# A change to a kernel

A Trainium2 kernel in raw Bass. Each change is traced through the code before it is run; then its result is given, and at the end why.

## The inputs

From the reference program:

~~~python
D_MODEL = 1024
BATCH = 1
SEQ = 256
DEPTH = 1
DEC_BATCH = 1
DEC_SEQ = 64
PAST_LEN = 128
CHUNK = 64
SSM_HEADS = 16
SSM_HEAD_DIM = 64
D_SSM = SSM_HEADS * SSM_HEAD_DIM
SSM_GROUPS = 2
D_STATE = 128
CONV_W = 4
D_CONV = D_SSM + 2 * SSM_GROUPS * D_STATE
SSD_CHUNK = CHUNK
ATT_HEADS = 8
ATT_HEAD_DIM = 64
D_ATT = ATT_HEADS * ATT_HEAD_DIM
LEFT_CHUNKS = 8
ATT_LEFT = LEFT_CHUNKS * CHUNK
BAND = ATT_LEFT + CHUNK
REL_CLIP = 128
ATT_SCALE = ATT_HEAD_DIM ** -0.5
D_MIX = D_SSM + D_ATT
D_IN_PROJ = D_SSM + D_CONV + SSM_HEADS + 3 * D_ATT
N_EXPERTS = 32
TOP_K = 4
D_FF = D_MODEL
SWIGLU_ALPHA = 1.702
SWIGLU_LIMIT = 7.0
MOE_BLOCK = 128
EPS = 1e-5
kernel_name = "hybrid_ssd_chunkattn_moe_stream_step"
_drawn_inputs = setup_inputs
def setup_inputs(seed: int = 0) -> dict:
    key = jax.random.key(seed)
    ks = jax.random.split(key, 25)
    f32 = jnp.float32
    nrm = lambda k, shape, s: jax.random.normal(k, shape, f32) * s
    att_rows = min(ATT_LEFT, PAST_LEN)
    dt0 = jnp.exp(jax.random.uniform(ks[10], (DEPTH, SSM_HEADS), f32, math.log(1e-3), math.log(1e-1)))
    return {
        'x_prompt': nrm(ks[0], (BATCH, SEQ, D_MODEL), 1.0),
        'x_sample': nrm(ks[1], (DEC_BATCH, DEC_SEQ, D_MODEL), 1.0),
        'cache_k': nrm(ks[2], (DEPTH, DEC_BATCH, att_rows, ATT_HEADS, ATT_HEAD_DIM), 1.0),
        'cache_v': nrm(ks[3], (DEPTH, DEC_BATCH, att_rows, ATT_HEADS, ATT_HEAD_DIM), 1.0),
        'state_conv': nrm(ks[4], (DEPTH, DEC_BATCH, CONV_W - 1, D_CONV), 1.0),
        'state_ssm': nrm(ks[5], (DEPTH, DEC_BATCH, SSM_HEADS, SSM_HEAD_DIM, D_STATE), 0.1),
        'norm_mix_g': 1.0 + nrm(ks[6], (DEPTH, D_MODEL), 0.02),
        'w_in': nrm(ks[7], (DEPTH, D_MODEL, D_IN_PROJ), D_MODEL ** -0.5),
        'conv_w': nrm(ks[8], (DEPTH, CONV_W, D_CONV), CONV_W ** -0.5),
        'conv_b': nrm(ks[9], (DEPTH, D_CONV), 0.02),
        'dt_bias': dt0 + jnp.log(-jnp.expm1(-dt0)),
        'a_log': jnp.log(jax.random.uniform(ks[11], (DEPTH, SSM_HEADS), f32, 1.0, 16.0)),
        'd_skip': 1.0 + nrm(ks[12], (DEPTH, SSM_HEADS), 0.1),
        'ssm_norm_g': 1.0 + nrm(ks[13], (DEPTH, D_SSM), 0.02),
        'att_norm_g': 1.0 + nrm(ks[14], (DEPTH, D_ATT), 0.02),
        'rel_bias_table': nrm(ks[15], (DEPTH, ATT_HEADS, 2 * REL_CLIP + 1), 0.1),
        'w_out': nrm(ks[16], (DEPTH, D_MIX, D_MODEL), D_MIX ** -0.5),
        'norm_ffn_g': 1.0 + nrm(ks[17], (DEPTH, D_MODEL), 0.02),
        'w_router': nrm(ks[18], (DEPTH, D_MODEL, N_EXPERTS), D_MODEL ** -0.5),
        'b_router': nrm(ks[19], (DEPTH, N_EXPERTS), 0.01),
        'w_gate_up': nrm(ks[20], (DEPTH, N_EXPERTS, D_MODEL, 2 * D_FF), D_MODEL ** -0.5),
        'b_gate_up': nrm(ks[21], (DEPTH, N_EXPERTS, 2 * D_FF), 0.02),
        'w_down': nrm(ks[22], (DEPTH, N_EXPERTS, D_FF, D_MODEL), D_FF ** -0.5),
        'b_down': nrm(ks[23], (DEPTH, N_EXPERTS, D_MODEL), 0.02),
        'norm_final_g': 1.0 + nrm(ks[24], (D_MODEL,), 0.02),
    }
def setup_inputs(seed=0):
    import zlib
    import numpy as np
    out = dict(_drawn_inputs(seed))
    spreads = {}
    factors = {'b_gate_up': 6.84, 'b_down': 7.736, 'norm_final_g': 2.837}
    for name, (base, spread) in spreads.items():
        noise = np.random.default_rng([zlib.crc32(name.encode()), seed]).standard_normal(out[name].shape)
        drawn = base * np.exp(spread * noise) if base else spread * noise
        out[name] = jnp.asarray(drawn.astype(out[name].dtype))
    for name, factor in factors.items():
        out[name] = (out[name] * factor).astype(out[name].dtype)
    return out
~~~

## The kernel

This version passes the check below. Parts that the changes do not touch are left out, as marked.

~~~python
import numpy as np
import concourse.bass as bass
from concourse import mybir
from contextlib import ExitStack
D = 1024
SP, SS = 256, 64
HEADS, P_HEAD, NSTATE, GROUPS = 16, 64, 128, 2
D_SSM = HEADS * P_HEAD
D_CONV = D_SSM + 2 * GROUPS * NSTATE
TAPS = 4
AH, AD = 8, 64
D_ATT = AH * AD
D_MIX = D_SSM + D_ATT
# ... lines 14 to 20 left out
ROWS = [128, 128, 64]
NT = 3
HCOL = [0, 128, 259]
HC = 323
# ... lines 25 to 29 left out
MT = D_MIX // 128
SLOTS, SLOT = 6, 4096
FRONT_SLOTS = 5
CAP = 64
HALF = 512
C_Z, C_XBC, C_DT = 0, D_SSM, D_SSM + D_CONV
C_Q = C_DT + HEADS
W_IN_CHUNKS = [C_XBC, C_XBC + 512, C_XBC + 1024, C_Z, C_Z + 512, C_Q, C_Q + 512, C_Q + 1024]
N_IN, N_OUT = len(W_IN_CHUNKS), 3
FRONT = N_IN + N_OUT
GU_CHUNKS, DN_CHUNKS = 4, 2
EXPERT_SLOT = (1, 2, 3, 4, 0, 5)
N_GAIN, N_HEAD, N_LATE = 6, 6, 4
# ... lines 43 to 49 stand in the diff
def build(nc, x_prompt, x_sample, cache_k, cache_v, state_conv, state_ssm,
          norm_mix_g, w_in, conv_w, conv_b, dt_bias, a_log, d_skip, ssm_norm_g,
          att_norm_g, rel_bias_table, w_out, norm_ffn_g, w_router, b_router,
          w_gate_up, b_gate_up, w_down, b_down, norm_final_g,
          y_prompt, y_sample, k_prompt, v_prompt, conv_prompt, ssm_prompt,
          k_sample, v_sample, conv_sample, ssm_sample):
    f32, i32, u32, f32r, bf16 = (mybir.dt.float32, mybir.dt.int32, mybir.dt.uint32, mybir.dt.float32r,
                                 mybir.dt.bfloat16)
    ALU = mybir.AluOpType
    ACT = mybir.ActivationFunctionType
    X = mybir.AxisListType.X
    ctx = ExitStack()
    with ctx:
# ... lines 63 to 68 left out
        r2 = sb("r2", [128, 2584])
# ... lines 70 to 72 left out
        r6 = sb("r6", [128, 4096])
# ... lines 74 to 80 left out
        before = sb("before", [1, NE], i32)
# ... lines 82 to 94 left out
        sel = sb("sel", [128, CAP], bf16)
        pm = sb("pm", [128, NT, 128], bf16)
        spare = sb("spare", [128, 1440])
        b_gu3 = sb("b_gu3", [128, 2 * D], bf16)
        yy2 = sb("yy2", [128, 2, HALF], f32r)
        def view(region, at, *dims):
            n = int(np.prod(dims))
            v = region[:, at:at + n]
            if len(dims) == 2:
                return v.rearrange("p (a b) -> p a b", b=dims[1])
            if len(dims) == 3:
                return v.rearrange("p (a b c) -> p a b c", b=dims[1], c=dims[2])
            return v
# ... lines 108 to 114 stand in the diff
        mixS = late_slot[:, 0:8 * TC].rearrange("p (k n) -> p k n", n=TC)
        mixA = late_slot[:, 8 * TC:12 * TC].rearrange("p (k n) -> p k n", n=TC)
        s_out = (late_slot[:, 2560:3584].rearrange("p (c n) -> p c n", n=NSTATE), view(r2, 1536, 8, NSTATE))
        pad = view(r3, 0, CT, HC + 3)
        xs = view(r3, 0, NT, D)
        bt = view(r3, 3072, NT, 256)
        xn = view(r3, 0, NT, D)
        ot = xn[:, :, 0:D_ATT]
        praw = r4[0:88, 0:128]
        conv = view(r4, 0, CT, HC)
        qk = view(r4, 0, 8, HC)
        eq = r4[:, 0:NT * TOPK * NE].rearrange("p (t k e) -> p t k e", k=TOPK, e=NE)
        hst = view(r5, 0, D_SSM)
        hst_s = view(r5, 1024, D_SSM)
        acc = view(r5, 2048, 8, P_HEAD)
        vt = view(e1, 0, NT, D_ATT)
        ck = view(e2, 0, D_ATT)
        cv = view(e2, 512, D_ATT)
        ckT = view(e2, 1024, 4, PAST)
        sq = ck
        hraw = view(r6, 0, D_CONV)
        tab = r6[0:AH, 1536:1536 + NREL]
        ext = r6[0:AH, 1800:2183]
        iota_i = r6[:, 2200:2201 + TC].bitcast(i32)
        pidx_i = r6[:, 2199:2200].bitcast(i32)
        bias = view(r6, 0, AH, 256)
        sc = view(r6, 2048, 4, 256)
        pT = view(r6, 3072, 8, 128)
        scratch = view(r6, 3072, D)
        dau = view(r6, 0, 8, 128)
        ee2 = (view(r6, 1024, 8, 128), view(e3, 0, 8, 128))
        xdt2 = (view(r6, 2048, 8, P_HEAD), view(e3, 1024, 8, P_HEAD))
        xw2 = (view(r6, 2560, 8, P_HEAD), view(e3, 1536, 8, P_HEAD))
        yo = view(r6, 3072, 8, P_HEAD)
        gm = view(r6, 3584, GROUPS, 128)
        hfT = (view(r6, 0, KD, 128), view(r6, 1024, KD, 128), view(r6, 2048, KD, SS))
        squares = view(r2, 0, D)
        xe = view(r6, 0, HALF)
        xt = view(r6, 512, 4, 2, CAP)
        ug = view(r6, 1024, HALF)
        sg = view(r6, 1536, HALF)
        uu = view(r6, 2048, HALF)
        ac = view(r6, 2560, HALF)
        at = view(r6, 3072, 4, 2, CAP)
# ... lines 159 to 167 left out
        gates4 = view(r6, 3584, NT, 4, NE)
# ... lines 169 to 181 left out
        xrest = view(r2, 1536, D)
        gfin = view(r2, 512, D)
        lgp = (view(r2, 1024, 128), view(r2, 1152, 128), view(r2, 1280, SS))
        chosen01 = view(r2, 1408, NE)
# ... lines 186 to 208 left out
        dt = sb("dt", [128, NT, HEADS])
        dA = sb("dA", [128, NT, HEADS])
        edec = sb("edec", [128, NT, 48])
        stat = sb("stat", [128, 24])
        mx = sb("mx", [128, 4])
        sm = sb("sm", [128, 4])
        rs = sb("rs", [128, 4])
        m8 = sb("m8", [128, NT, 8])
        i8 = sb("i8", [128, NT, 8], u32)
        ps4 = sb("ps4", [128, NT])
        pidx = sb("pidx", [128, 1])
        PS = ctx.enter_context(nc.psum_tensor("PS", [128, 8, 512], f32))
# ... lines 221 to 227 stand in the diff
            xt_mm xt_ev gu_mm gate_mm gs_used gs_used1 gs_used2 ds_used g_ready sig_ready glu_ready up_ready act_ready
            comb_mm o_ev c_ready at_mm at_ev d_mm yy_ready turns_ready turns_mm order_ready bej_ready bej_mm b_hi brow_ready yyl_ready sel_ready rows_in up_in
            gates_ready gates_mm hi_ready mid_ready rest_ready xb_ready pcur_ready gates_held sqrt4 fin_ready y_out
            vchain achain pchain""".split()
        s = {n: sem(n) for n in names}
        x_in = [sem(f"x_in{t}") for t in range(NT)]
        xres_in = [sem(f"xres_in{t}") for t in range(NT)]
        w_full = [sem(f"w_full{i}") for i in range(SLOTS)]
        block = ctx.enter_context(nc.Block())
        def bank(b, rows=128):
            return PS[0:rows, b, :]
        def bc(ap, *shape):
# ... lines 240 to 247 left out
        def _(sp):
            def load(slot, k, src):
                sp.dma_start(ring[:, slot, :].rearrange("p (k n) -> p k n", k=k), src).then_inc(w_full[slot], 16)
            def wait_used(i):
                if i < 3:
                    sp.wait_ge(s["proj_mm"], 4 * i + 4)
                elif i < 5:
                    sp.wait_ge(s["proj_mm"], 12 + NT * (i - 2))
                elif i < N_IN:
                    sp.wait_ge(s["lane_mm"], (LANE_Q, LANE_K, LANE_V)[i - 5])
                elif i < N_IN + 2:
                    sp.wait_ge(s["out_mm"], SSD_PARTS)
                else:
                    sp.wait_ge(s["out_mm"], OUT_PARTS)
            for t in range(2):
                sp.dma_start(x[:, t, :], x_prompt[0, 128 * t:128 * t + 128, :]).then_inc(x_in[t], 16)
            sp.dma_start(x[0:SS, 2, :], x_sample[0, :, :]).then_inc(x_in[2], 16)
# ... lines 265 to 280 left out
            for c in range(GU_CHUNKS + DN_CHUNKS):
# ... lines 282 to 284 left out
                if c == 1:
                    sp.wait_ge(s["ext_out"], 17)
                    sp.wait_ge(s["seg_mm"], 6)
                    sp.wait_ge(s["y_mm"], 5)
                    for q in range(4):
                        sp.dma_start(bias[:, 2 * q:2 * q + 2, :], bass.AP(
                            table_d, head_of(q // 2, 2 * (q % 2)) * 383, [[1, 128], [2 * 383, 2], [1, 256]]))\
                            .then_inc(s["bias_in"], 16)
            sp.wait_ge(s["order_ready"], 1)
            used = ["gs_used", "gs_used1", "gs_used2", "gu_mm", "ds_used", "d_mm"]
            with sp.Fori(1, NE) as n:
                e = sp.value_load(order[0:1, bass.ds(n, 1)], min_val=0, max_val=NE - 1)
                first = sp.value_load(before[0:1, bass.ds(n, 1)], min_val=1, max_val=MAX_BLOCKS)
                for c in range(GU_CHUNKS + DN_CHUNKS):
                    sp.wait_ge(s[used[c]], first)
                    load_expert(e, c)
            for t in range(2):
                sp.wait_ge(s["fin_ready"], t + 1)
                sp.dma_start(y_prompt[0, 128 * t:128 * t + 128, :], xn[:, t, :]).then_inc(s["y_out"], 16)
# ... lines 304 to 310 stand in the diff
        def _(pool):
            g = nc.gpsimd
            npc = [0]
            def step(ins):
                npc[0] += 1
                ins.then_inc(s["pchain"], 1)
                pool.wait_ge(s["pchain"], npc[0])
            for m in (upper, lower, ident, ones):
                step(g.memset(m[:, :], 0.0 if m is ident else 1.0))
            step(g.affine_select(out=ident[:, :], in_=ident[:, :], compare_op=ALU.not_equal, fill=1.0,
                                 base=0, pattern=[[-1, 128]], channel_multiplier=1))
            step(g.affine_select(out=upper[:, :], in_=upper[:, :], compare_op=ALU.is_ge, fill=0.0,
# ... lines 323 to 344 left out
            pool.wait_ge(s["cso_ready"], 3)
            pool.dma_start(conv_prompt[0, 0], cso[0:3, :]).then_inc(s["cso_out"], 16)
            pool.dma_start(conv_sample[0, 0], cso[3:6, :]).then_inc(s["cso_out"], 16)
            def state_out(n, dst):
                if n == 0:
                    pool.wait_ge(s["lane_ev"], LANE_STATE)
# ... lines 351 to 353 left out
            def residual(t):
                pool.wait_ge(s["sqrt2"], t + 1)
                if t < 2:
                    pool.wait_ge(s["lane_mm"], LANE_MIX[t])
                else:
                    pool.wait_ge(s["turn_mm"], 1)
                src = x_prompt[0, 128 * t:128 * t + 128, :] if t < 2 else x_sample[0, :, :]
                pool.dma_start(x[0:ROWS[t], t, :], src).then_inc(xres_in[t], 16)
            def bias_rows(m, arrived):
                for part in PART_ROWS:
                    pool.dma_start(b_gu[part:part + NE, m, :], b_gate_up[0][:, D * m:D * m + D]).then_inc(arrived, 16)
            residual(0)
            state_out(0, ssm_prompt)
            bias_rows(0, s["rows_in"])
            residual(1)
# ... lines 369 to 378 stand in the diff
            for c in range(4):
                pool.dma_start(b_dn[32 * c:32 * c + 32], b_down[0][:, 512 * (c // 2):512 * (c // 2) + 512])\
                    .then_inc(s["up_in"], 16)
            residual(2)
            pool.wait_ge(s["sout_out"], 2 * 16)
            for m in range(2):
                raw, parts = b_gu[:, m, :], b_gu3[:, D * m:D * m + D]
                pool.wait_ge(s["b_hi"], 2 * m + 1)
                step(g.memset(parts[NE:2 * NE], 0.0))
                for low in PART_ROWS[1:]:
                    step(g.tensor_tensor(raw[low:128], raw[low:128], parts[low:128], ALU.subtract))
                    last = g.tensor_copy(parts[low:128], raw[low:128])
                    if low < PART_ROWS[-1]:
# ... lines 392 to 400 stand in the diff
        def _(act):
            a = nc.scalar
            ac_n = [0]
            def step(ins):
                ac_n[0] += 1
                ins.then_inc(s["achain"], 1)
                act.wait_ge(s["achain"], ac_n[0])
            def gain(dst, src):
                act.dma_start(dst, src).then_inc(s["gain_in"], 16)
            def head(dst, src):
                act.dma_start(dst, src).then_inc(s["head_in"], 16)
            for at0, src in ((0, norm_mix_g[0]), (8, norm_ffn_g[0]), (16, ssm_norm_g[0]), (24, att_norm_g[0]), (28, conv_b[0])):
# ... lines 413 to 433 left out
            def copy_rows(dst, t, cols, b, func=ACT.Copy):
# ... lines 435 to 440 left out
            for c in range(CT):
                act.wait_ge(s["proj_mm"], c + 1)
                a.activation(pad[:, c, 3:3 + HC], PS[:, c % 4, 0:HC], ACT.Copy).then_inc(s["proj_ev"], 1)
# ... lines 444 to 447 left out
            act.wait_ge(s["dtc_ready"], 1)
            step(a.activation(alog[:, :], alog[:, :], ACT.Exp))
            step(a.activation(dtt[:, :, :], dta[:, :, :], ACT.Exp, scale=-1.0))
            a.activation(dtt[:, :, :], dtt[:, :, :], ACT.Ln, bias=1.0).then_inc(s["ln_done"], 1)
            for h in range(2):
                for t in range(NT):
                    n = CT + NT * h + t
                    act.wait_ge(s["proj_mm"], n + 1)
                    copy_rows(z, t, slice(512 * h, 512 * h + 512), n % 4, ACT.Silu).then_inc(s["proj_ev"], 1)
            g = [0]
            def lane():
                g[0] += 1
                act.wait_ge(s["lane_mm"], g[0])
                return lane_bank(g[0] - 1)
            def feature_out(c):
                a.activation(qk[:, c, :], PS[:, lane(), 0:HC], ACT.Copy).then_inc(s["lane_ev"], 1)
# ... lines 464 to 470 stand in the diff
            def mixed_out(t, q):
                b = lane()
                for c in range(4):
                    last = mixed(t, 4 * q + c, b, 128 * c)
                last.then_inc(s["lane_ev"], 1)
            def state_rows(n, q, b):
                return a.activation(s_out[n][:, 4 * q:4 * q + 4, :], bank(b).rearrange("p (k n) -> p k n", k=4), ACT.Copy)
            def decays(t):
                rows = ROWS[t]
                act.wait_ge(s["gt_mm"], t + 1)
                a.activation(edec[0:rows, t, 0:32], PS[0:rows, 0, 0:32], ACT.Exp)
                a.activation(edec[:, t, 32:48], PS[:, 0, 32:48], ACT.Exp).then_inc(s["ed_ready"], 1)
            def segments_exp(i):
                rows = ROWS[i // 2]
                act.wait_ge(s["seg_mm"], i + 1)
                if i > 1:
                    act.wait_ge(s["y_mm"], i - 1)
                a.activation(ee2[i % 2][0:rows, :, 0:rows], seg_ps(PS, rows), ACT.Exp).then_inc(s["seg_exp"], 1)
# ... lines 489 to 529 left out
            norm_ssd(0)
            act.wait_ge(s["cso_out"], 2 * 16)
            mixed_out(0, 0)
            mixed_out(0, 1)
            feature_out(7)
            decays(2)
            segments_exp(4)
            values_out(0)
            values_out(1)
            segments_exp(5)
            values_out(2)
            for q in range(2):
                state_rows(0, q, lane()).then_inc(s["lane_ev"], 1)
            mixed_out(1, 0)
            mixed_out(1, 1)
            norm_ssd(1)
            for t in range(NT):
                keys_out(t)
            norm_ssd(2)
            for q in range(2):
                act.wait_ge(s["hst_mm"], q + 1)
                state_rows(1, q, 4 + q).then_inc(s["hst_ev"], 1)
            exponents(0)
            act.wait_ge(s["rec2"], 1)
            for q in range(2):
                a.activation(z[0:SS, 2, 512 * q:512 * q + 512], z[0:SS, 2, 512 * q:512 * q + 512], ACT.Identity,
                             scale=stat[0:SS, 18 + q:19 + q]).then_inc(s["mixn"], 1)
            exponents(1)
            act.wait_ge(s["cso_out"], 2 * 16)
            act.wait_ge(s["turn_mm"], 1)
            for k in range(8):
                last = mixed(2, k, 6, 64 * k)
            last.then_inc(s["mixS_ready"], 1)
            act.wait_ge(s["rows_in"], 3 * 16)
            a.activation(b_gu3[:, 0:D], b_gu[:, 0, :], ACT.Copy).then_inc(s["b_hi"], 1)
            exponents(2)
            act.wait_ge(s["up_in"], 7 * 16)
            a.activation(yy2[:, 0, :], b_dn, ACT.Copy).then_inc(s["b_hi"], 1)
            a.activation(b_gu3[:, D:2 * D], b_gu[:, 1, :], ACT.Copy).then_inc(s["b_hi"], 1)
            norm_att(0)
            exponents(3)
            act.wait_ge(s["sout_out"], 16)
            attended_out(0)
            exponents(4)
# ... lines 574 to 580 stand in the diff
                step(a.activation(squares[0:rows], x[0:rows, t, :], ACT.Square, accum_out=stat[0:rows, t:t + 1]))
                a.activation(stat[0:rows, 3 + t:4 + t], stat[0:rows, t:t + 1], ACT.Sqrt,
                             scale=1.0 / D, bias=stat[0:rows, 10:11]).then_inc(s["sqrt3"], 1)
            def high_parts(t):
                act.wait_ge(s["xn_ready"], t + 1)
                a.activation(xb[t][0:ROWS[t], 0, :], xn[0:ROWS[t], t, :], ACT.Copy).then_inc(s["hi_ready"], 1)
            def middle_parts(t):
                act.wait_ge(s["rest_ready"], t + 1)
                a.activation(middle_part(t), remainder(t), ACT.Copy).then_inc(s["mid_ready"], 1)
            def normalised_rows(t):
                rows = ROWS[t]
                act.wait_ge(s["rstd_ready"], t + 1)
                a.activation(xn[0:rows, t, :], x[0:rows, t, :], ACT.Identity, scale=stat[0:rows, 6 + t:7 + t])\
                    .then_inc(s["xn_ready"], 1)
            def half_turned(t):
                rows = ROWS[t]
                act.wait_ge(s["hf_mm"], 2 * t + 2)
                a.activation(hfT[t][:, 4:8, :], PS[:, hf_banks(t)[1], :].rearrange("p (k n) -> p k n", k=4)[:, :, 0:rows],
                             ACT.Copy).then_inc(s["hf_act"], 1)
            mean_square(0)
            half_turned(0)
            norm_att(2)
            normalised_rows(0)
            mean_square(1)
            half_turned(1)
# ... lines 606 to 611 stand in the diff
            a.activation(expo[:, :, :], expo[:, :, :], ACT.Exp).then_inc(s["pv_ready"], 1)
            for free in ("at_ev", "yy_ready"):
                act.sem_inc(s[free], 1)
            act.wait_ge(s["xe_mm"], 1)
            a.activation(xe, bank(3), ACT.Copy).then_inc(s["xe_ev"], 1)
            act.wait_ge(s["gates_mm"], 1)
            a.activation(place[:, 0:TC], PS[:, 4, 0:TC], ACT.Copy).then_inc(s["c_ready"], 1)
            def expert_pass(b):
                act.wait_ge(s["g_ready"], b + 1)
                a.activation(sg, ug, ACT.Sigmoid, scale=ALPHA).then_inc(s["sig_ready"], 1)
                act.wait_ge(s["ct_mm"], b + 1)
                act.wait_ge(s["comb_mm"], 6 * b + 6)
# ... lines 624 to 629 stand in the diff
                a.activation(yy2[:, 0, :], bank(2), ACT.Copy).then_inc(s["yy_ready"], 1)
            expert_pass(0)
            for t in range(NT):
                middle_parts(t)
            act.wait_ge(s["route_ready"], 1)
            total = act.value_load(blocks[0:1, 0:1], min_val=NE, max_val=MAX_BLOCKS)
            with act.Fori(1, total) as b:
                expert_pass(b)
            a.activation(stat[:, 11:12], stat[:, 10:11], ACT.Sqrt)
            for t in range(NT):
                act.wait_ge(s["o_ev"], 6 * total + 2 * t + 4)
                step(a.activation(r6[0:ROWS[t], 0:D], x[0:ROWS[t], t, :], ACT.Square,
                                  accum_out=stat[0:ROWS[t], t:t + 1]))
# ... lines 643 to 645 left out
        def _(dve):
# ... lines 647 to 666 left out
            for i in range(6):
                t, h, rows = i // 2, i % 2, ROWS[i // 2]
                dve.wait_ge(s["hT_mm"], i + 1)
                v.tensor_tensor(hT[:, 4 * h:4 * h + 4, HCOL[t]:HCOL[t] + rows],
# ... lines 671 to 690 left out
            v.tensor_copy(cst[:, :, 3:6], pad[:, :, HC:HC + 3]).then_inc(s["cst_ready"], 1)
            dve.wait_ge(s["cst_ready"], 1)
# ... lines 693 to 704 left out
            v.tensor_tensor(dta[:, :, :], dA[:, :, :], dt[:, :, :], ALU.max).then_inc(s["dtc_ready"], 1)
# ... lines 706 to 709 left out
            dve.wait_ge(s["ln_done"], 1)
# ... lines 711 to 725 left out
            def segments(i):
                t, gg, rows = i // 2, i % 2, ROWS[i // 2]
                v.tensor_tensor(dau[0:rows, :, 0:rows], bc(dA[0:rows, t, 8 * gg:8 * gg + 8].unsqueeze(2), rows, 8, rows),
                                bc(upper[0:rows, 0:rows].unsqueeze(1), rows, 8, rows), ALU.mult)\
                    .then_inc(s["dau_ready"], 1)
            def operands(i):
# ... lines 732 to 745 left out
                if i < 5:
                    dve.wait_ge(s["seg_mm"], i + 1)
                    segments(i + 1)
                dve.wait_ge(s["seg_exp"], i + 1)
# ... lines 750 to 779 left out
            for i in range(3):
                dve.wait_ge(s["cst_mm"], i + 1)
                v.tensor_copy(cso[0:6, 512 * i:512 * i + 512], PS[0:6, 5 + i, :]).then_inc(s["cso_ready"], 1)
# ... lines 783 to 1019 left out
            step(v.tensor_tensor(few[0:1], upto[0:1], by_turn[0:1, 0, 0:NE], ALU.subtract))
            step(v.tensor_copy(before[:, :], few[0:1]))
            step(v.tensor_copy(order[:, :], by_turn[0:1, 1, 0:NE]))
            dve.sem_inc(s["order_ready"], 1)
            step(v.tensor_tensor(few, by_turn[:, 1, 1:NE + 1], by_turn[:, 1, 0:NE], ALU.subtract))
            step(v.tensor_scalar(done[:, 0, :], upto, pidx[:, 0:1], None, ALU.is_le))
            step(v.tensor_tensor(done[:, 1, :], done[:, 0, :], by_turn[:, 0, 0:NE], ALU.mult))
            step(v.tensor_tensor(done[:, 2, :], done[:, 0, :], few, ALU.mult))
            step(v.tensor_reduce(bej[:, :], done, axis=X, op=ALU.add))
            v.tensor_tensor(bej[:, 1:2], pidx[:, :], bej[:, 1:2], ALU.subtract).then_inc(s["bej_ready"], 1)
            one_hots(0)
            step(v.tensor_copy(blocks[:, :], upto[0:1, NE - 1:NE]))
            dve.wait_ge(s["pv_ready"], 1)
# ... lines 1033 to 1038 stand in the diff
            step(v.tensor_scalar(turn_of[:, :], PS[0:1, 3, 0:128], float(NE - 1), None, ALU.min))
            step(v.tensor_scalar(place_of[:, :], PS[0:1, 3, 128:256], 0.0, None, ALU.max))
            v.tensor_copy(expert_of[:, :], PS[0:1, 3, 256:384]).then_inc(s["route_ready"], 1)
            dve.wait_ge(s["gates_ready"], 1)
            step(v.tensor_copy(pg[:, :, NT:2 * NT].rearrange("p e t -> p t e"), gates4[:, :, 0, :]))
            dve.wait_ge(s["route_ready"], 1)
            dve.sem_inc(s["o_ev"], 2)
            dve.wait_ge(s["c_ready"], 1)
            for low in (NE, 3 * NE):
                v.tensor_tensor(place[low:low + NE, 0:TC], PS[low:low + NE, 4, 0:TC],
                                place[low:low + NE, 0:TC].bitcast(f32), ALU.subtract).then_inc(s["gates_held"], 1)
            dve.wait_ge(s["gates_held"], 2)
            dve.sem_inc(s["yyl_ready"], 1)
# ... lines 1052 to 1103 left out
        def _(pe):
            mm = nc.tensor.matmul
            def tr(out, in_):
                k = in_.shape[0]
                return nc.tensor.transpose(out, in_, ident[0:k, 0:k])
            pe.wait_ge(s["consts"], 1)
            for i in range(6):
                t, h, rows = i // 2, i % 2, ROWS[i // 2]
                if i == 2:
                    pe.wait_ge(s["gain_in"], N_GAIN * 16)
                    tr(PS[:, 7, 0:88], praw[:, :]).then_inc(s["par_mm"], 1)
                pe.wait_ge(s["xnorm"], t + 1)
                for q in range(4):
                    k = 4 * h + q
                    last = tr(PS[:, i, 128 * q:128 * q + rows], x[0:rows, t, 128 * k:128 * k + 128])
                last.then_inc(s["hT_mm"], 1)
            def idle_products(b, n):
                for _ in range(n):
                    mm(PS[:, b, 384:512], ident[:, :], ident[:, :], start=True, stop=True)
            pe.wait_ge(s["cvhist_in"], 16)
            for c in range(CT):
                last = tr(PS[:, 6, 3 * c:3 * c + 3], hraw[0:3, 128 * c:128 * c + 128])
            last.then_inc(s["hist_mm"], 1)
            pe.wait_ge(s["par_ready"], 1)
            idle_products(7, START_IDLE)
# ... lines 1129 to 1153 left out
            def tokens(w, t):
                def emit(b):
                    for k in range(KD):
                        last = rows_by(b, t, hT[:, k, HCOL[t]:HCOL[t] + ROWS[t]], w[:, k, :], k == 0, k == KD - 1)
                    return last
                return emit
            def dt_rows(t):
                for k in range(KD):
                    last = mm(PS[0:ROWS[t], 4, 16 * t:16 * t + 16], hT[:, k, HCOL[t]:HCOL[t] + ROWS[t]], wdt[:, k, :],
# ... lines 1163 to 1176 left out
            for q in range(4):
                last = tr(PS[:, 7, 128 * q:128 * q + 128], ck[:, 128 * q:128 * q + 128])
# ... lines 1179 to 1181 left out
            for q in range(2):
                for c in range(4):
                    last = tr(PS[:, 5 + q, 128 * c:128 * c + 128], s_raw[:, 4 * q + c, :])
# ... lines 1185 to 1189 left out
            pe.wait_ge(s["dtc_ready"], 1)
            pe.wait_ge(s["sraw_ev"], 2)
            for t in range(NT):
                rows, hc = ROWS[t], slice(HCOL[t], HCOL[t] + ROWS[t])
                for h in range(2):
                    if t:
                        pe.wait_ge(s["t2_dve"], 3 * t - 2 + h)
                    for q in range(4):
                        last = tr(PS[0:rows, 5 + h, 128 * q:128 * q + 128], conv[:, 4 * h + q, hc])
# ... lines 1199 to 1201 left out
                for q in range(2):
                    last = tr(PS[0:rows, 4, 64 + 128 * q:64 + 128 * q + 128], conv[:, XT + q, hc])
# ... lines 1204 to 1206 left out
            pe.wait_ge(s["cst_ready"], 1)
            pe.wait_ge(s["ck_ready"], 1)
            pe.wait_ge(s["t2_dve"], 9)
            for i in range(3):
                for q in range(4):
                    last = tr(PS[0:6, 5 + i, 128 * q:128 * q + 128], cst[:, 4 * i + q, :])
                last.then_inc(s["cst_mm"], 1)
            for t in range(1, NT):
                group(tokens(w, t))
            g = [0]
            def lane():
                if g[0] >= 2:
                    pe.wait_ge(s["lane_ev"], g[0] - 1)
                g[0] += 1
                return lane_bank(g[0] - 1)
            def feature_lane(w, m):
# ... lines 1223 to 1233 stand in the diff
                for c in range(4):
                    last = tr(PS[:, b, 128 * c:128 * c + 128], z[:, t, 512 * q + 128 * c:512 * q + 128 * c + 128])
                last.then_inc(s["lane_mm"], 1)
            def state_lane(q):
                pe.wait_ge(s["yb_free"], 4)
                b = lane()
                for c in range(4):
                    last = tr(PS[:, b, 128 * c:128 * c + 128], hst[:, 512 * q + 128 * c:512 * q + 128 * c + 128])
                last.then_inc(s["lane_mm"], 1)
            def sums(t):
                rows, hc = ROWS[t], slice(HCOL[t], HCOL[t] + ROWS[t])
                if t:
# ... lines 1246 to 1253 left out
                last.then_inc(s["gt_mm"], 1)
            def segment_sums(i):
                rows = ROWS[i // 2]
                pe.wait_ge(s["dau_ready"], i + 1)
                if i % 2 == 0:
                    sums(i // 2)
                if i:
                    pe.wait_ge(s["seg_exp"], i)
# ... lines 1262 to 1264 left out
                last.then_inc(s["seg_mm"], 1)
            def chunk_outputs(i):
                t, gg, rows = i // 2, i % 2, ROWS[i // 2]
                hc = slice(HCOL[t], HCOL[t] + rows)
# ... lines 1269 to 1282 left out
            def ssd_part(n):
                t, h, gg = (n // 4, n // 2 % 2, n % 2) if n < 8 else (2, n - 8, 0)
                if n % 4 == 0:
                    if t < 2:
                        pe.wait_ge(s["lane_ev"], LANE_MIX[t])
# ... lines 1288 to 1303 left out
            pe.wait_ge(s["cso_ready"], 3)
# ... lines 1305 to 1322 left out
            chunk_outputs(2)
            feature_lane(wk, 3)
            segment_sums(4)
            wv = chunk(7)
            value_lane(wv, 0)
            chunk_outputs(3)
            value_lane(wv, 1)
            segment_sums(5)
            value_lane(wv, 2)
            state_lane(0)
            state_lane(1)
            chunk_outputs(4)
# ... lines 1335 to 1345 stand in the diff
                    pe.wait_ge(s["mx_ready"], i - 1)
                for h in range(4):
                    head = head_of(hg, h)
                    par = slice(64 * (head % 2), 64 * (head % 2) + 64)
                    q_ = qk[par, head // 2, HCOL[t]:HCOL[t] + rows]
                    o = PS[0:rows, 2 * (i % 2) + h // 2, :]
                    at0 = 256 * (h % 2)
                    if t < 2:
                        nk = 128 * (t + 1)
                        last = mm(o[:, at0:at0 + nk], q_, qk[par, 4 + head // 2, 0:nk], start=True, stop=True)
                    else:
                        mm(o[:, at0:at0 + PAST], q_, ckT[par, head // 2, :], start=True, stop=True)
                        last = mm(o[:, at0 + PAST:at0 + PAST + SS], q_,
                                  qk[par, 4 + head // 2, HCOL[2]:HCOL[2] + SS], start=True, stop=True)
                last.then_inc(s["qk_mm"], 1)
            def turn_weights(i):
# ... lines 1362 to 1366 left out
                for h in range(4):
                    for kk, nk in enumerate(keys):
                        c = len(keys) * h + kk
                        last = tr(PS[0:nk, 4 + c // 4, 128 * (c % 4):128 * (c % 4) + rows],
                                  sc[0:rows, h, 128 * kk:128 * kk + nk])
                last.then_inc(s["pT_mm"], 1)
            def weigh_values(i):
# ... lines 1374 to 1378 left out
                for h in range(4):
                    head = head_of(hg, h)
                    for kk, nk in enumerate(keys):
                        c = len(keys) * h + kk
                        if t == 2:
                            vals = (cv[:, :], vt[0:SS, 2, :])[kk]
                        else:
                            vals = vt[:, kk, :]
# ... lines 1387 to 1389 left out
            def turn_attended(t):
                rows = ROWS[t]
                pe.wait_ge(s["o_ready"], (3, 4, 6)[t])
                for c in range(4):
                    last = tr(PS[:, att_turn_bank(t), 128 * c:128 * c + rows], ot[0:rows, t, 128 * c:128 * c + 128])
# ... lines 1395 to 1414 left out
            def turn_rows(t):
                rows = ROWS[t]
                pe.wait_ge(s["out_ev"], (12, 14, OUT_PARTS)[t])
                for h in range(2):
                    for c in range(4):
                        last = tr(PS[:, hf_banks(t)[h], 128 * c:128 * c + rows],
# ... lines 1421 to 1434 left out
            pe.wait_ge(s["lane_ev"], LANES)
# ... lines 1436 to 1439 left out
            for q in range(2):
                for c in range(4):
                    last = tr(PS[:, 4 + q, 128 * c:128 * c + 128], hst_s[:, 512 * q + 128 * c:512 * q + 128 * c + 128])
                last.then_inc(s["hst_mm"], 1)
            pe.wait_ge(s["seg_exp"], 6)
# ... lines 1445 to 1455 left out
            for k in range(8):
                last = tr(PS[:, 6, 64 * k:64 * k + 64], z[0:SS, 2, 128 * k:128 * k + 128])
# ... lines 1458 to 1485 left out
            att_part(4)
            logits(0)
            turn_rows(1)
            att_part(5)
            idle_products(3, 1)
            partial_logits(1)
            pe.wait_ge(s["chosen_ready"], 1)
            mm(PS[:, 6, 0:NE], upper[:, :], chosen[:, 0, :], start=True, stop=True)
            mm(PS[:, 6, NE:2 * NE], ones[:, :], chosen[:, 0, :], start=True, stop=False)
            turn_rows(2)
            logits(1)
            idle_products(4, 2)
# ... lines 1498 to 1510 stand in the diff
            mm(PS[:, 2, 0:NE], ones[0:SS, :], chosen[0:SS, 2, :], start=False, stop=True).then_inc(s["pos_mm"], 1)
            def gather_first(b):
                pe.wait_ge(s["first_ready"], 3 * b + 3)
                for t in range(NT):
                    for h in range(2):
                        last = mm(PS[64 * h:64 * h + 64, 3, :], pm32[0:ROWS[t], t, 64 * h:64 * h + 64],
                                  xn[0:ROWS[t], t, 512 * h:512 * h + 512], start=(t == 0), stop=(t == NT - 1))
                last.then_inc(s["xe_mm"], 1)
            def gather(b):
                pe.wait_ge(s["p_ready"], 3 * b + 3)
                pe.wait_ge(s["xb_ready"], NT)
                for t in range(NT):
# ... lines 1523 to 1528 left out
            def turn(b):
                pe.wait_ge(s["xe_ev"], b + 1)
                for c in range(4):
                    last = tr(PS[:, 3, 128 * c:128 * c + 128], every_fourth(xe, c))
                last.then_inc(s["xt_mm"], 1)
            def places(b):
                if isinstance(b, int):
# ... lines 1536 to 1539 left out
            def combine(b, t):
                if t == 0:
                    if isinstance(b, int):
# ... lines 1543 to 1555 left out
            def gates_turned():
                pe.wait_ge(s["gates_ready"], 1)
                for t in range(NT):
                    last = tr(PS[:, 4, TCOL[t]:TCOL[t] + ROWS[t]], gates4[0:ROWS[t], t, :, :].rearrange("p a e -> p (a e)"))
                last.then_inc(s["gates_mm"], 1)
            def tables_turned():
                pe.wait_ge(s["bej_ready"], 1)
                for c in range(3):
                    last = tr(PS[0:1, 3, 128 * c:128 * c + 128], bej[:, c:c + 1])
                last.then_inc(s["bej_mm"], 1)
            def expert_pass(b, n, outputs, beside=None):
# ... lines 1567 to 1609 left out
                for c in range(4):
                    last = tr(PS[:, 4, 128 * c:128 * c + 128], every_fourth(ac, c))
                last.then_inc(s["at_mm"], 1)
                pe.wait_ge(s["c_ready"], b + 2)
                places(b + 1)
                turn(b + 1)
                pe.wait_ge(s["at_ev"], b + 2)
                for c in range(DN_CHUNKS):
                    i = GU_CHUNKS + c
                    pe.wait_ge(w_full[EXPERT_SLOT[i]], expert_arrival(i) + 16 * n)
                    w = ring[:, EXPERT_SLOT[i], :].rearrange("p (k n) -> p k n", k=4)
                    for kk in range(4):
                        for h in range(2):
                            last = mm(PS[64 * h:64 * h + 64, 2, :], at[:, kk, c, :],
# ... lines 1624 to 1635 stand in the diff
            pe.wait_ge(s["brow_ready"], 2)
            expert_pass(0, 0, outputs=3, beside=True)
            pe.wait_ge(s["zeros_ready"], 1)
            total = pe.value_load(blocks[0:1, 0:1], min_val=NE, max_val=MAX_BLOCKS)
            with pe.Fori(1, total) as b:
                expert_pass(b, pe.value_load(turn_of[0:1, bass.ds(b, 1)], min_val=0, max_val=NE - 1), outputs=1)
            for t in range(NT):
                combine(total - 1, t)
def head_of(group, n):
    return 4 * group + 2 * (n % 2) + n // 2
def backwards(v, at, n):
# ... lines 1647 to 1652 stand in the diff
    return (7, 7, 7, 0, 7, 1)[n]
def lgt_bank(t):
    return (4, 0, 7)[t]
def out_banks(t):
    return ((6, 7), (2, 4), (6, 7))[t]
def ssd_bank(n):
    return 0 if n < 2 else 7
def att_turn_bank(t):
    return (6, 1, 1)[t]
def hf_banks(t):
    return ((2, 3), (5, 6), (2, 3))[t]
def seg_ps(PS, rows):
    v = PS[0:rows, 2:4, 0:4 * rows]
# ... lines 1666 to 1689 left out
~~~

## The check

Each version is built for the chip and then run in the instruction-level simulator with its race detector on. The run must end, and the outputs must be finite and agree with the reference within bounds. A version can fail by a data race, a semaphore race, a deadlock, NaN or inf, wrong values, a read of memory that it has not written, or a refusal by the build. The simulator fills memory that was never written with NaN and refuses most reads of bytes that still belong to an earlier tile. The race detector takes semaphore waits and drains, with what follows from them, as order. Queue order serves between TensorE's matmuls and transposes, except in the row-tile case below; on another engine it does not order a compute instruction's write after an earlier compute instruction's read, whatever the distance. It also counts as data races, when nothing orders them, two engines on one PSUM bank and 32-partition quadrant, reads included; two matmuls from different row tiles of one tiling mode into one bank and quadrant; and two Pool instructions in which different Q7 cores both read or both write the same 16 partitions, the cores being counted from each operand's start partition. A wait on an engine's compute instruction covers its earlier compute instructions. Most reads of SBUF or PSUM bytes last written under another tensor's name are refused, padding included.

## Change 1, to the kernel above

~~~diff
--- before.py
+++ after.py
@@ -43,7 +43,7 @@
 PART_ROWS = (0, 64, 96)
 KEYS = ([128], [128, 128], [PAST, SS])
 MAX_BLOCKS = NE + TC * TOPK // CAP
-LANE_Q, LANE_K, LANE_V, LANE_STATE, LANES = 4, 10, 13, 15, 20
+LANE_Q, LANE_K, LANE_V, LANE_STATE, LANES = 4, 10, 13, 15, 17
 LANE_MIX = (9, 17)
 SSD_PARTS, OUT_PARTS = 10, 16
 START_IDLE = 5
@@ -108,7 +108,7 @@
         x = view(r1, 0, NT, D)
         z = view(r1, 0, NT, D)
         hT = view(r2, 0, KD, HC)
-        kt = view(r2, 0, NT, D_ATT)
+        kt = view(r6, 2560, NT, D_ATT)
         late_slot = ring[:, SLOTS - 1, :]
         s_raw = late_slot[:, 0:1024].rearrange("p (c n) -> p c n", n=NSTATE)
         cso = late_slot[:, 1024:1024 + D_CONV]
@@ -221,7 +221,7 @@
         table_d = nc.dram_tensor("bias_table_clipped", (AH, 383), f32)
         names = """consts gain_in head_in late_in eps_ready par_mm par_ready cvhist_in ext_out bias_in sraw_in gfin_in ssq xnorm
             hT_mm hT_ready hist_mm hist_ev ck_mm ck_ready sraw_mm sraw_ev proj_mm proj_ev conv_done silu_done dt_mm t2_mm t2_dve
-            dtc_ready ln_done cst_ready cst_mm cso_ready cso_out ktv_out lane_mm lane_ev dau_ready seg_mm seg_exp gt_mm
+            dtc_ready ln_done cst_ready cst_mm cso_ready cso_out vt_out kt_out key_mm key_ev lane_mm lane_ev dau_ready seg_mm seg_exp gt_mm
             gm_ready ed_ready m_ready xw_ready y_mm y_ev yb_free hst_mm hst_ev sout_out sqrt2 rec2 mixn turn_mm mixS_ready
             qk_mm mx_ready exp_ready pT_mm pT_ready pv_mm o_ready sqrt5 att_mm mixA_ready out_mm out_ev
             sqrt3 rstd_ready xn_ready hf_mm hf_dve hf_act lgp_mm pl_ready lgt_mm chosen_ready chosen01_ready rexp pv_ready pos_mm first_ready zeros_ready route_ready p_ready xe_mm ct_mm xe_ev
@@ -304,7 +304,8 @@
             sp.wait_ge(s["fin_ready"], 3)
             sp.dma_start(y_sample[0, :, :], xn[0:SS, 2, :]).then_inc(s["y_out"], 16)
             sp.wait_ge(s["y_out"], 48)
-            sp.wait_ge(s["ktv_out"], 6 * 16)
+            sp.wait_ge(s["vt_out"], NT * 16)
+            sp.wait_ge(s["kt_out"], NT * 16)
             sp.wait_ge(s["cso_out"], 2 * 16)
             sp.wait_ge(s["sout_out"], 2 * 16)
         @block.gpsimd
@@ -369,10 +370,8 @@
             pool.wait_ge(s["lane_ev"], LANES)
             for t in range(NT):
                 rows = ROWS[t]
-                kd = k_prompt[0, 0, 128 * t:128 * t + 128] if t < 2 else k_sample[0, 0]
                 vd = v_prompt[0, 0, 128 * t:128 * t + 128] if t < 2 else v_sample[0, 0]
-                pool.dma_start(kd.rearrange("n h d -> n (h d)"), kt[0:rows, t, :]).then_inc(s["ktv_out"], 16)
-                pool.dma_start(vd.rearrange("n h d -> n (h d)"), vt[0:rows, t, :]).then_inc(s["ktv_out"], 16)
+                pool.dma_start(vd.rearrange("n h d -> n (h d)"), vt[0:rows, t, :]).then_inc(s["vt_out"], 16)
             state_out(1, ssm_sample)
             pool.wait_ge(s["y_ev"], 6)
             bias_rows(1, s["up_in"])
@@ -392,9 +391,14 @@
                         step(last)
                 last.then_inc(s["brow_ready"], 1)
                 pool.wait_ge(s["brow_ready"], m + 1)
+            for t in range(NT):
+                kd = k_prompt[0, 0, 128 * t:128 * t + 128] if t < 2 else k_sample[0, 0]
+                pool.wait_ge(s["key_ev"], t + 1)
+                pool.dma_start(kd.rearrange("n h d -> n (h d)"), kt[0:ROWS[t], t, :]).then_inc(s["kt_out"], 16)
             pool.wait_ge(s["route_ready"], 1)
             g.memset(xb2[0:64, 1, :], 0.0).then_inc(s["zeros_ready"], 1)
-            pool.wait_ge(s["ktv_out"], 6 * 16)
+            pool.wait_ge(s["vt_out"], NT * 16)
+            pool.wait_ge(s["kt_out"], NT * 16)
             pool.wait_ge(s["gates_held"], 1)
             pool.dma_start(gfin, norm_final_g.rearrange("(a n) -> a n", a=1).to_broadcast([128, D])).then_inc(s["gfin_in"], 16)
         @block.scalar
@@ -464,7 +468,8 @@
             def values_out(t):
                 copy_rows(vt, t, slice(0, 512), lane()).then_inc(s["lane_ev"], 1)
             def keys_out(t):
-                a.activation(kt[0:ROWS[t], t, :], PS[0:ROWS[t], lane(), :], ACT.Copy).then_inc(s["lane_ev"], 1)
+                act.wait_ge(s["key_mm"], t + 1)
+                a.activation(kt[0:ROWS[t], t, :], PS[0:ROWS[t], key_bank(t), :], ACT.Copy).then_inc(s["key_ev"], 1)
             def mixed(t, k, b, at):
                 return a.activation(mixS[:, k, TCOL[t]:TCOL[t] + ROWS[t]], PS[:, b, at:at + ROWS[t]], ACT.Identity,
                                     scale=gout[:, k:k + 1])
@@ -574,7 +579,7 @@
             norm_att(1)
             attended_out(1)
             exponents(5)
-            act.wait_ge(s["ktv_out"], 6 * 16)
+            act.wait_ge(s["vt_out"], NT * 16)
             def mean_square(t):
                 rows = ROWS[t]
                 act.wait_ge(s["out_ev"], (12, 14, OUT_PARTS)[t])
@@ -606,6 +611,8 @@
             normalised_rows(1)
             mean_square(2)
             normalised_rows(2)
+            for t in range(NT):
+                keys_out(t)
             for t in range(NT):
                 high_parts(t)
             act.wait_ge(s["rexp"], 1)
@@ -624,6 +631,8 @@
                 a.activation(place[:, :], PS[:, 5, 0:128 * NT], ACT.Copy).then_inc(s["c_ready"], 1)
                 act.wait_ge(s["xe_mm"], b + 2)
                 a.activation(xe, bank(3), ACT.Copy).then_inc(s["xe_ev"], 1)
+                if isinstance(b, int):
+                    act.wait_ge(s["kt_out"], NT * 16)
                 act.wait_ge(s["at_mm"], b + 1)
                 a.activation(at.rearrange("p a b c -> p (a b c)"), bank(4), ACT.Copy).then_inc(s["at_ev"], 1)
                 act.wait_ge(s["d_mm"], b + 1)
@@ -1033,6 +1042,7 @@
             step(v.tensor_tensor(expo[:, :, :], expo[:, :, :], chosen[:, :, :], ALU.mult))
             step(v.tensor_reduce(ps4[:, :], expo[:, :, :], axis=X, op=ALU.add))
             step(v.reciprocal(ps4[:, :], ps4[:, :]))
+            dve.wait_ge(s["kt_out"], NT * 16)
             v.tensor_tensor(gates4, bc(expo[:, :, :].unsqueeze(2), 128, NT, 4, NE),
                             bc(ps4[:, :].unsqueeze(2).unsqueeze(3), 128, NT, 4, NE), ALU.mult).then_inc(s["gates_ready"], 1)
             dve.wait_ge(s["bej_mm"], 1)
@@ -1223,11 +1233,10 @@
                 features(w, m)(lane()).then_inc(s["lane_mm"], 1)
             def value_lane(w, t):
                 tokens(w, t)(lane()).then_inc(s["lane_mm"], 1)
-            def key_lane(t):
-                b = lane()
+            def keys_turned(t):
                 for q in range(4):
-                    last = tr(PS[0:ROWS[t], b, 128 * q:128 * q + 128], qk[:, 4 + q, HCOL[t]:HCOL[t] + ROWS[t]])
-                last.then_inc(s["lane_mm"], 1)
+                    last = tr(PS[0:ROWS[t], key_bank(t), 128 * q:128 * q + 128], qk[:, 4 + q, HCOL[t]:HCOL[t] + ROWS[t]])
+                last.then_inc(s["key_mm"], 1)
             def mixed_lane(t, q):
                 pe.wait_ge(s["y_ev"], 2 * t + 2)
                 b = lane()
@@ -1335,11 +1344,8 @@
             mixed_lane(1, 0)
             mixed_lane(1, 1)
             ssd_part(0)
-            key_lane(0)
             ssd_part(1)
             chunk_outputs(5)
-            key_lane(1)
-            key_lane(2)
             def scores(i):
                 t, hg, rows = i // 2, i % 2, ROWS[i // 2]
                 if i >= 2:
@@ -1498,13 +1504,14 @@
             partial_logits(2)
             idle_products(4, 2)
             logits(2)
-            idle_products(1, 2)
+            keys_turned(0)
             pe.wait_ge(s["chosen_ready"], 2)
             mm(PS[:, 6, NE:2 * NE], upper[:, :], chosen[:, 1, :], start=False, stop=True).then_inc(s["pos_mm"], 1)
             pe.wait_ge(s["chosen01_ready"], 1)
             mm(PS[:, 5, 0:NE], ones[:, :], chosen01, start=True, stop=False)
             mm(PS[:, 2, 0:NE], ones[:, :], chosen01, start=True, stop=False)
-            idle_products(1, 4)
+            keys_turned(1)
+            keys_turned(2)
             pe.wait_ge(s["chosen_ready"], 3)
             for at0 in (0, SS):
                 mm(PS[at0:at0 + SS, 5, 0:NE], upper[0:SS, 0:SS], chosen[0:SS, 2, :], start=False, stop=True)
@@ -1624,12 +1631,13 @@
                                       w[:, kk, 512 * h:512 * h + 512], start=(c == 0 and kk == 0),
                                       stop=(c == 1 and kk == 3))
                     last.then_inc(s[("ds_used", "d_mm")[c]], 1)
-            idle_products(1, 5)
+            idle_products(7, 5)
             pe.wait_ge(s["xn_ready"], NT)
             gather_first(0)
-            idle_products(1, 2)
+            idle_products(7, 2)
             turn(0)
-            idle_products(1, 2)
+            idle_products(7, 2)
+            pe.wait_ge(s["key_ev"], NT)
             pe.wait_ge(s["turns_ready"], 1)
             mm(PS[:, 2, 64:66 + 2 * NE], ones[0:NE, :], at_turn[0:NE].rearrange("p a e -> p (a e)"),
                start=True, stop=True).then_inc(s["turns_mm"], 1)
@@ -1647,6 +1655,8 @@
     return v[:, :, at:at - n:-1] if at >= n else v[:, :, at::-1]
 def every_fourth(v, c):
     return v.rearrange("p (n k) -> p n k", k=4)[:, :, c]
+def key_bank(t):
+    return (1, 4, 0)[t]
 def lane_bank(n):
     return (7, 1)[n % 2]
 def att_bank(n):
~~~

### Trace

1. Hunks in order.
 - LANES goes from 20 to 17.
 - `kt` moves from r2 0..1536 to r6 2560..4096.
 - Semaphore `ktv_out` becomes `vt_out` and `kt_out`; `key_mm` and `key_ev` are new.
 - SP's final waits are split.
 - Pool stores values early, and keys after the bias parts.
 - ACT `keys_out` uses `key_mm`, `key_ev` and `key_bank`, and runs after `normalised_rows(2)`.
 - ACT waits for `vt_out` before `mean_square`, and for `kt_out` before the first `at` write.
 - DVE waits for `kt_out` before `gates4`.
 - PE: `key_lane` becomes `keys_turned` in banks 1, 4, 0, partly replacing idle products; three other idle products move to bank 7; a `key_ev` wait is added.

2. Lane counts. PE's last lanes are now `mixed_lane(1, 0)` and `mixed_lane(1, 1)`, numbers 16 and 17. ACT's last are `mixed_out(1, 0)` and `mixed_out(1, 1)`, also 16 and 17. LANE_MIX[1] = 17 and LANE_STATE = 15 are untouched, as the keys came last. The removed `lane()` calls carried `lane_ev` waits of 16, 17 and 18. Which later writes to banks 7 and 1 needed them? Between them stand only `ssd_part(0)` and `ssd_part(1)`, both in bank 0 by `ssd_bank`, and `chunk_outputs(5)`, which used neither pending lane. Then `pe.wait_ge(s["lane_ev"], LANES)` with 17 covers every lane evacuation before scores write bank 1. Closed, except that the body of `chunk_outputs` is left out.

3. Columns of r6. `kt` tile 0 is 2560..3072, tile 1 is 3072..3584, tile 2 is 3584..4096 on 64 rows.
 - `sc` is 2048..3072, `pT` and `scratch` 3072..4096.
 - `hfT[2]` is 8*64 from 2048, ending at 2560, so it touches but does not overlap.
 - `ac` is 2560..3072, `at` 3072..3584, `gates4` 3584..3968.

4. Can `kt` be written while attention still uses `sc` or `pT`? `keys_out(0)` waits for `key_mm` >= 1, set by transposes after `att_part(5)` and `logits(2)`. A wait on PE covers its earlier instructions, so the reads of `sc` and `pT` are over; the evacuation into `pT` preceded those reads. ACT's own `exponents` precede `mean_square`, whose `step` waits on `achain`. Closed on the printed lines.

5. The other direction, overwriting `kt` before its store finishes. Pool waits for `key_ev` t+1, then adds 16 three times. DVE waits for 48 before `gates4`, and its `ac` writes of pass 0 come later in its program. ACT waits for 48 before `at` when b is the integer 0; later passes follow that. The Trainium skill's DMA page says only the full count means the data landed, and two DMAs sharing a semaphore can mislead an intermediate wait. Every `kt_out` wait is for all 48, and every `vt_out` wait is for its whole 48. Closed.

6. r2 now lacks `kt`. `squares` at 0..1024 covers old `hT`. PE's last reads of `hT` are the value lanes, and ACT has waited for those lanes. `s_out[1]` begins at 1536, beyond `squares`. `gfin` waits for both stores and `gates_held`. Closed.

7. The keys' source lives longer: `qk[:, 4:8]` occupies r4 1292..2584. The visible later view is `eq`, 3*TOPK*NE = 3*4*32 = 384 columns, below 1292. Views on lines 159 to 167, 169 to 181 and 186 to 208 are left out, so any other tenant cannot be tested. Work after `pos_mm` 2 is ordered behind the transposes, since `keys_turned(1)` and `(2)` precede it. ACT's `high_parts` follow `keys_out`, hence all three transposes. No conflict shows.

8. PSUM bank 1, `keys_turned(0)`. Its last contents were `att_part(5)`, `att_bank(5)` = 1. `turn_rows(2)` waited for `out_ev` 16, which covers that evacuation. ACT reads bank 1 later; PE's idle products left bank 1 for bank 7, and the next possible use is the expert pass, after `key_ev` 3. Closed.

9. Banks 4 and 0, tiles 1 and 2. `lgt_bank` gives 4 for tile 0 and 0 for tile 1. Could a DVE read of the logits still be open? Both transposes stand after `chosen_ready` >= 2. The passing code already wrote bank 4 with `idle_products(4, 2)` after only `chosen_ready` 1, so logits reads there precede that mark; bank 0 has the same structure after mark 2, though its DVE lines are left out. `gates_turned` writes bank 4 inside the pass, behind `key_ev` 3. Open accumulations are in banks 6, 5 and 2; a transpose clears bits only in its own bank, so 1, 4 and 0 do them no harm.

10. Bank 7 idle products: `lgt_bank(2)` = 7. They come after `pos_mm`, behind `chosen_ready` 3, so the logits were consumed. Output parts in bank 7 were evacuated by `out_ev` 16. Closed.

11. Is there a cycle? ACT needs `key_mm` 1, 2, 3 before `high_parts`. PE needs `chosen_ready` 2 and `chosen01_ready` before `key_mm` 2. If DVE needed `hi_ready` before those, it would hang. DVE's lines 783 to 1019 are left out; but ACT uses `rest_ready` only after `expert_pass(0)`, and nothing printed puts `hi_ready` before routing. `logits(2)` has no printed need of `high_parts`.

12. The remaining chain: ACT `key_ev` 3 needs `rstd_ready` and `key_mm` 3. Pool reaches the key stores after `b_hi` 3, issued before `norm_att(0)`, and after its `residual(2)` and `sout_out`. DVE waits for `kt_out` after `order_ready` and `bej_ready`. PE's `key_ev` wait precedes `turns_mm`, but all transposes are already issued. ACT's Exp giving `pv_ready` follows `keys_out`, with no need of DVE's later work. Pool waits for `route_ready` only after issuing key stores, while DVE sets it after `kt_out`. No cycle.

13. Operands. The fp32 transposes have 128 partitions in, 128 or 64 rows out, 512 columns in one bank; tile 2 writes partitions 0..63 and only those are read. ACT reads PSUM and writes fp32 SBUF. Pool stores from SBUF. `key_ev` and `key_mm` have one incrementing engine each, in order. `gates4` covers all rows and is written before it is read.

14. Weighing. No fault follows from the printed lines. The riskiest new access is DVE's `gates4` write over tile 2 of `kt`, closed by `dve.wait_ge(s["kt_out"], NT * 16)`. What remains open is hidden tenants of r6 2560..4096 or r4 1292..2584, and the place of DVE's `hi_ready` wait. The forecast is a pass.

Verdict before the run: it passes the check (chance of passing: 77 in 100).

### Result

The version deadlocked.

~~~text
DeadlockException: Deadlock detected!
simulate(): machine quiescent with 18 timeline(s) still parked — deadlock:
  core 0 I-1016: parked on SemWait { wait: SyncWait { sync_type: semaphore, id: 155, ant_name: Some("sqrt2"), wait_mode: sem_ge_imm, wait_value: Some(3), wait_reg: None }, receive_overhead_ns: 7 }
  core 0 I-2215: parked on SemWait { wait: SyncWait { sync_type: semaphore, id: 153, ant_name: Some("hst_ev"), wait_mode: sem_ge_imm, wait_value: Some(2), wait_reg: None }, receive_overhead_ns: 12 }
  core 0 I-234: parked on SemWait { wait: SyncWait { sync_type: semaphore, id: 153, ant_name: Some("hst_ev"), wait_mode: sem_ge_imm, wait_value: Some(2), wait_reg: None }, receive_overhead_ns: 8 }
  core 0 I-449: parked on SemWait { wait: SyncWait { sync_type: semaphore, id: 137, ant_name: Some("key_mm"), wait_mode: sem_ge_imm, wait_value: Some(1), wait_reg: None }, receive_overhead_ns: 8 }
[cut]
~~~

## Trying a fix

The printed part of the message, which is cut after four waits, shows `key_mm` parked at 1, `sqrt2` at 3 and `hst_ev` at 2. Change 1 added a late loop over `keys_out(t)` after `normalised_rows(2)`, but the old loop between `norm_ssd(1)` and `norm_ssd(2)` on ACT stayed. The rewritten `keys_out(0)` waits there for `key_mm` 1, which PE supplies only in `keys_turned(0)`, after attention and `logits(2)`. ACT therefore never reaches `norm_ssd(2)`, the likely source of `sqrt2` 3 for `residual(2)`, nor `state_rows(1, q, 4 + q)`, which raises `hst_ev` to 2. PE's attention needs ACT's `exponents`, so the cycle closes. A repair must leave only the late calls. Moving the transposes forward instead would write `kt` over live `sc` and `pT`.

~~~diff
--- before.py
+++ after.py
@@ -549,6 +549,4 @@
             mixed_out(1, 1)
             norm_ssd(1)
-            for t in range(NT):
-                keys_out(t)
             norm_ssd(2)
             for q in range(2):
~~~

ACT now goes from `norm_ssd(1)` to `norm_ssd(2)` without needing a key transpose, and the late loop supplies exactly three `key_ev` increments. `LANES` stays 17, since the removed calls no longer touched `lane_ev`. The patch adds no access. What the deadlock may have hidden is a left-out tenant of r6 2560..4096, an unfinished reader of bank 0 or 4, or a left-out DVE wait that closes another cycle; the printed order makes a pass more likely. Chance of passing: 80 in 100.

The patched version passed the check.

The run confirms that removing the old loop ends the deadlock; the patched version was not run on a chip. The patch cures the fault and gives up nothing of the change. The try says that moving the transposes forward "would write `kt` over live `sc` and `pT`", but they are not yet live there. At the old place `exponents(0)` is still ahead on ACT: `kt` would cover `xw2[0]`, `yo` and `gm`, and `sc` and `pT` would later overwrite it.

## Why change 1 failed

The rule that decides the case comes from the code and the message: an engine's program passes no unmet wait. Before the change the same loop was safe, because it waited for `lane_mm`, raised by `key_lane`, which PE issued before the scores. A chip would hang too; the Trainium skill's page on debugging hangs names an unsatisfiable set of semaphore waits as a usual cause.

The trace in hindsight. Step 1 wrote that `keys_out` "runs after `normalised_rows(2)`", taking the added loop for a move. Step 2 passed the old place when it named `mixed_out(1, 1)` as ACT's last lane. Step 4 used only the late call. Step 11 asked the right question but looked only at `high_parts` and routing. Step 12 concluded "No cycle" from the late site alone, which is false, as is its claim that `key_ev` 3 needs `rstd_ready`: the early loop stands ahead of that wait. Step 14's "No fault follows from the printed lines" is false too, since the kept loop and its late producer are both printed.

Listing every call of the edited helper in ACT's printed order would have shown six `keys_out` calls for three `key_mm` increments, the first of them ahead of `state_rows(1, q, 4 + q)` and `exponents(0)`, ACT work that PE needs before it can turn the keys.

The doubts that step 14 left open were not where the fault lay: the patched version passed with those lines unchanged.

To carry over. When a change edits a helper's wait or moves the producer it waits for, list all the calls left in the resulting program and test each against the producer's new position, since an added call without a removed one is not a move.
